# A change to a kernel

A Trainium2 kernel in raw Bass. Each change is traced through the code before it is run; then its result is given, and at the end why.

## The inputs

From the reference program:

~~~python
D_MODEL = 2048
BATCH = 1
SEQ = 256
DEPTH = 1
DEC_BATCH = 8
DEC_SEQ = 8
PAST_LEN = 256
PAGE_SIZE = 128
F32 = jnp.float32
N_META = 16
RMS_EPS = 1e-6
M_H = 4
M_DK = 128
M_DV = 256
M_CHUNK = 64
F_BIAS_INIT = 3.0
A_H = 8
A_DH = 128
IDX_H = 16
IDX_D = 64
TOPK_MAX = 256
Q_BLOCK = 128
REL_BUCKETS = 32
REL_MAX_DIST = 128
PEER_H = 8
PEER_DQ = 256
N_KEYS = 128
N_EXPERTS = N_KEYS * N_KEYS
PEER_TOPK = 16
PEER_BLOCK = 128
IN_SPLITS = (M_H * M_DK, M_H * M_DK, M_H * M_DV, M_H * M_DV, M_H, M_H,
             A_H * A_DH, A_H * A_DH, A_H * A_DH, IDX_H * IDX_D, IDX_D, IDX_H)
P_IN = sum(IN_SPLITS)
MIX = M_H * M_DV + A_H * A_DH
kernel_name = 'mlstm_dsa_peer_hybrid_step'
_drawn_inputs = setup_inputs
def setup_inputs(seed: int = 0) -> dict:
    key = jax.random.key(seed)
    ks = jax.random.split(key, 24)
    n_pages = PAST_LEN // PAGE_SIZE
    n_used = DEC_BATCH * n_pages
    n_pool = n_used + max(1, n_used // 4)
    def nrm(k, shape, s):
        return jax.random.normal(k, shape, F32) * s
    page_table = jax.random.permutation(ks[8], n_pool)[:n_used].reshape(DEC_BATCH, n_pages).astype(jnp.int32)
    return {
        'x_prompt': nrm(ks[0], (BATCH, SEQ, D_MODEL), 1.0),
        'x_sample': nrm(ks[1], (DEC_BATCH, DEC_SEQ, D_MODEL), 1.0),
        'cache_k': nrm(ks[2], (DEPTH, n_pool, PAGE_SIZE, A_H, A_DH), 1.0),
        'cache_v': nrm(ks[3], (DEPTH, n_pool, PAGE_SIZE, A_H, A_DH), 1.0),
        'cache_kidx': nrm(ks[4], (DEPTH, n_pool, PAGE_SIZE, IDX_D), 1.0),
        'state_C': nrm(ks[5], (DEPTH, DEC_BATCH, M_H, M_DK, M_DV), 0.1),
        'state_n': nrm(ks[6], (DEPTH, DEC_BATCH, M_H, M_DK), 0.1),
        'state_m': nrm(ks[7], (DEPTH, DEC_BATCH, M_H), 1.0),
        'page_table': page_table,
        'meta_tokens': nrm(ks[9], (N_META, D_MODEL), 1.0),
        'rel_bias': nrm(ks[10], (REL_BUCKETS, A_H), 0.5),
        'final_norm_g': 1.0 + nrm(ks[11], (D_MODEL,), 0.02),
        'norm1_g': 1.0 + nrm(ks[12], (DEPTH, D_MODEL), 0.02),
        'w_in': nrm(ks[13], (DEPTH, D_MODEL, P_IN), D_MODEL ** -0.5),
        'b_i': nrm(ks[14], (DEPTH, M_H), 0.1),
        'b_f': F_BIAS_INIT + nrm(ks[15], (DEPTH, M_H), 0.1),
        'mh_norm_g': 1.0 + nrm(ks[16], (DEPTH, M_H * M_DV), 0.02),
        'w_out': nrm(ks[17], (DEPTH, MIX, D_MODEL), MIX ** -0.5),
        'norm2_g': 1.0 + nrm(ks[18], (DEPTH, D_MODEL), 0.02),
        'peer_wq': nrm(ks[19], (DEPTH, D_MODEL, PEER_H * PEER_DQ), D_MODEL ** -0.5),
        'peer_k1': nrm(ks[20], (DEPTH, PEER_H, N_KEYS, PEER_DQ // 2), (PEER_DQ // 2) ** -0.5),
        'peer_k2': nrm(ks[21], (DEPTH, PEER_H, N_KEYS, PEER_DQ // 2), (PEER_DQ // 2) ** -0.5),
        'peer_u': nrm(ks[22], (DEPTH, N_EXPERTS, D_MODEL), D_MODEL ** -0.5),
        'peer_v': nrm(ks[23], (DEPTH, N_EXPERTS, D_MODEL), PEER_H ** -0.5),
    }
def setup_inputs(seed=0):
    import zlib
    import numpy as np
    out = dict(_drawn_inputs(seed))
    spreads = {}
    factors = {'final_norm_g': 8.423, 'b_f': 8.0, 'mh_norm_g': 3.107, 'norm2_g': 3.274}
    for name, (base, spread) in spreads.items():
        noise = np.random.default_rng([zlib.crc32(name.encode()), seed]).standard_normal(out[name].shape)
        drawn = base * np.exp(spread * noise) if base else spread * noise
        out[name] = __import__('jax').numpy.asarray(drawn.astype(out[name].dtype))
    for name, factor in factors.items():
        out[name] = (out[name] * factor).astype(out[name].dtype)
    return out
~~~

## The kernel

This version passes the check below. Parts that the changes do not touch are left out, as marked.

~~~python
from contextlib import ExitStack
import numpy as np
import concourse.bass as bass
from concourse import mybir
ALU = mybir.AluOpType
ACT = mybir.ActivationFunctionType
F32 = mybir.dt.float32
I32 = mybir.dt.int32
U32 = mybir.dt.uint32
FR = mybir.dt.float32r
AX_X = mybir.AxisListType.X
P = 128
D = 2048
KC = D // P
META, SEQ, SB, ST = 16, 256, 8, 8
TP = META + SEQ
TS = SB * ST
T = TP + TS
N = SEQ + TS
MH, DK, DV = 4, 128, 256
AH, DH = 8, 128
IH, ID = 16, 64
TOPK_P = 64
PAST, PAGE = 256, 128
TOPK_S = (PAST + ST) // 4
KS = PAST + ST
# ... lines 27 to 35 left out
J_MQ, J_MK, J_MV, J_MO, J_AQ, J_AK, J_AV, J_IQ = 0, 4, 8, 16, 24, 32, 40, 48
NJ = 56
# ... lines 38 to 81 left out
    at, packed, col = {}, [], 0
    for name, a in out.items():
        at[name] = (col, a.shape)
# ... lines 85 to 87 left out
def plan_jobs():
    jobs = []
# ... lines 90 to 93 left out
    jobs += [("nat", i, q) for i in range(4) for q in range(7)]
    jobs += [("cols",), ("wcol",), ("n0",), ("bias", 0), ("bias", 1)]
    for h in range(MH):
        jobs += [("mR", h)] + [("mS", h, j) for j in range(3)]
        jobs += [("mN", h, 0), ("mN", h, 1), ("mC", h)]
        jobs += [("mT", h, 0), ("mT", h, 1)]
    for h in range(MH):
        jobs += [("sR", h), ("sW", h), ("sS", h), ("sN", h), ("sT", h)]
        jobs += [("sC", h, b) for b in range(SB)]
    jobs += [("nout",)]
    jobs += [("bt", h) for h in range(AH)] + [("bs",)]
    for i in range(2):
        jobs += [("ix", i, h) for h in range(IH)]
        for h in range(AH + 1):
# ... lines 108 to 120 stand in the diff
    jobs += [(("wo", 0, d), d) for d in range(4)] + [(("xt", 0, q), q) for q in range(4)]
    jobs += [(("wq", 0, d), d) for d in range(4)] + query_jobs(0)
    jobs += pair_jobs("wo") + [(("xt", t, q), q) for t in (1, 2) for q in range(4)]
    jobs += pair_jobs("wq") + query_jobs(1) + query_jobs(2)
    order, home, turn, used = {}, {}, {}, [0] * 8
    for n, (key, b) in enumerate(jobs):
        order[key], home[key], turn[key] = n, b, used[b]
        used[b] += 1
    return order, home, turn
def build(nc, a, o, consts, const_at):
# ... lines 131 to 133 left out
    def at(name, offset, shape, dt=F32):
        return nc.alloc_sbuf_tensor_at(name, shape, dt, offset=base + offset, align_bytes=4)
# ... lines 136 to 147 left out
    def tail_sync(sp, out):
        def half_read(r):
            part, row = r // (2 * KC), r % (2 * KC)
            key = ("wo", "wq")[part % 2]
            k, f = (row // 2, row % 2) if part < 2 else (row % KC, row // KC)
            if k == KC - 1:
                take(sp, (key, 0 if part < 2 else 2, 2 * f + 1))
# ... lines 155 to 162 left out
                sp.dma_start(wk[r % NW][:], w[P * k:P * k + P, HD * f:HD * f + HD]).then_inc(wk_in[r % NW], 16)
        def broadcast(dst, src, done):
# ... lines 165 to 172 stand in the diff
            sp.dma_start(h1[2][TS * n:TS * n + TS, :], xs).then_inc(S["xr_in"], 16)
        broadcast(g2, a["norm2_g"][0], "g2_in")
# ... lines 175 to 183 left out
    def tail_tensor(pe, open_bank, close, flip):
# ... lines 185 to 200 left out
        def product(part, lhs, beside):
            key = ("wo", "wq")[part % 2]
            if part < 2:
                outs = [open_bank((key, 0, d)) for d in range(4)]
# ... lines 205 to 214 left out
            for f in range(2):
                outs = [[open_bank((key, t, 2 * f + d)) for d in range(2)] for t in (1, 2)]
# ... lines 217 to 227 left out
        def project(g, beside):
# ... lines 229 to 248 left out
            for t in tiles:
                for q, what in ((0, "qt"), (1, "qt"), (0, "pS"), (2, "qt"), (1, "pS"), (3, "qt"), (2, "pS"), (3, "pS")):
                    b = open_bank((what, t, q))
                    evacuated(pe, (("wq" if what == "qt" else "qt"), t, q))
                    for n in range(4):
                        part = slice((4 * q + n) * P, (4 * q + n + 1) * P)
                        if what == "qt":
                            mm = flip(b[:, n * P:(n + 1) * P], qqn[t][:, part], P)
                        else:
                            mm = pe.matmul(b[:, n * P:(n + 1) * P], x2T[t][:, 4 * q + n, :], kT12[:, 4 * q + n, :], start=True, stop=True)
# ... lines 259 to 265 stand in the diff
            point[0] += 1
            while done[0] < rounds_by(point[0]) - 1:
# ... lines 268 to 273 left out
    def tail_scalar(act, link):
        def exp_gate(t, h):
            act.wait_ge(S["best_done"], PH * t + h + 1)
            nc.scalar.activation(gate[t][:, h, :], gate[t][:, h, :], ACT.Exp, accum_out=gsum[t][:, h:h + 1]).then_inc(S["gate_exp"], 1)
# ... lines 278 to 377 left out
    def tail_vector(dve, link):
# ... lines 379 to 391 left out
        def head_step(t, h, u):
# ... lines 393 to 409 left out
            else:
                key_of(1)
                nc.vector.scalar_tensor_tensor(expert[t][:, PK * h:PK * h + PK], slot[:, 0, :], float(NK), slot[:, 1, :], ALU.mult, ALU.add).then_inc(S["e_done"], 1)
# ... lines 413 to 423 left out
        def diagonal(r):
# ... lines 425 to 430 left out
            nc.vector.tensor_scalar(diag[r % ND][:, 0:COLS[t]], src, dots[t % 2][:, j:j + 1], weight[:, j:j + 1], ALU.mult, ALU.mult).then_inc(S["diag_done"], 1)
        def row_mean(t):
# ... lines 433 to 435 left out
            nc.vector.tensor_scalar(ssq[0:w, 0:1], yst[0:w, 0:1], 1.0 / D, EPS, ALU.mult, ALU.add).then_inc(S["sums_ms"], 1)
# ... lines 437 to 445 left out
        def one_dot(r):
# ... lines 447 to 449 left out
            nc.vector.tensor_tensor_reduce(u, u, x2n[t][:], 1.0, 0.0, ALU.mult, ALU.add, dots[t % 2][:, j:j + 1]).then_inc(S["dot_done"], 1)
# ... lines 451 to 456 left out
        def project(g, beside):
# ... lines 458 to 475 left out
            for t in tiles:
                link(nc.vector.tensor_reduce(nst[t][:, 5:6], nst[t][:, 0:4], AX_X, ALU.add))
                ins = nc.vector.tensor_scalar(nst[t][:, 4:5], nst[t][:, 5:6], 1.0 / D, EPS, ALU.mult, ALU.add)
# ... lines 479 to 482 left out
            for t in tiles:
                link(nc.vector.reciprocal(nst[t][:, 5:6], nst[t][:, 4:5]))
                for q in range(4):
                    part = slice(512 * q, 512 * q + 512)
                    nc.vector.scalar_tensor_tensor(x2n[t][:, part], h1[t][:, part], nst[t][:, 5:6], g2[:, part], ALU.mult, ALU.mult).then_inc(S["x2n_done"], 1)
# ... lines 488 to 495 stand in the diff
        ins.then_inc(S["mix_dup"], 1)
# ... lines 497 to 528 left out
    with ctx:
# ... lines 530 to 536 left out
        PR = 29696
        CH = T * 4
        projT = at("projT", PR, [P, NJ, T])
        xnat = at("xnat", PR, [P, 3, D])
        WR = PR + NJ * CH
# ... lines 542 to 544 left out
        mixC = at("mixC", WR + 33024 + 16384, [P, KC, TS])
        mix = (mixA, mixB, mixC)
        NR = WR + 33024 + KC * CH
        mv_nat = at("mv_nat", NR, [P, 4, MH, DV + 1])
        av_nat = at("av_nat", NR + 16448, [P, 4, AH * DH])
# ... lines 550 to 560 left out
        def const(name):
            c, shape = const_at[name]
            return c1[0:shape[0], c - NC0:c - NC0 + shape[1]]
# ... lines 564 to 575 left out
        ikT = at("ikT", rows + 10 * CH, [P, T])
# ... lines 577 to 586 left out
        pages = at("pages", small + 40, [1, SB * 2], I32)
# ... lines 588 to 601 left out
        MX = WR + 33024
# ... lines 603 to 605 left out
        nki = at("nki", MX + 8320, [P, 4, ID])
        bt = at("bt", WR, [P, AH, BTW])
        bt_raw = at("bt_raw", NR, [P, AH, BTW])
        bs_raw = at("bs_raw", NR + 12800, [AH * ST, KS])
        score = at("score", AV, [P, TP])
        keep = at("keep", AV + 1088, [P, TP])
        top8 = at("top8", AV + 2176, [P, 8])
        relu = [at(f"relu{s}", AV + 2208 + s * 1088, [P, TP]) for s in range(3)]
        logit = [at(f"logit{s}", AV + 5472 + s * 1088, [P, TP]) for s in range(2)]
# ... lines 615 to 637 stand in the diff
        wk = [at(f"wk{n}", 100352 + 4096 * n, [P, HD]) for n in range(NW)]
        TK = 124928
# ... lines 640 to 669 left out
        rb_dram = nc.dram_tensor("rb_dram", (AH, RW), F32).ap()
        bank_free = [sem(f"bank_free{i}") for i in range(8)]
        mm_ready = sem("mm_ready")
        S = {n: sem(n) for n in (
            "const_in", "ki_sent", "v_sent", "m_sent", "nsa_done", "attn_done", "small_in", "x_in",
            "ws_in", "ws_hi", "ws_lo", "gate_rows", "bhot_in", "bt_in", "act_step", "vec_step", "square", "square_used",
            "rnorm_sqrt", "rnorm_done", "xn_done", "xnh_done", "xnl_done", "w_hi", "w_lo", "w_in0", "w_in1",
# ... lines 677 to 683 stand in the diff
            "dot_done", "gelu_done", "diag_done", "acc_done", "sums_sq", "sums_ms", "sums_rms", "y_done", "gf_in",
        )}
        row_in = [sem(f"row_in{n}") for n in range(NG)]
        wk_in = [sem(f"wk_in{n}") for n in range(NW)]
        def take(eng, key):
            eng.wait_ge(mm_ready, JOB[key] + 1)
            return bank[HOME[key]]
        def give(ins, key):
            return ins.then_inc(bank_free[HOME[key]], 1)
        def evacuated(eng, key):
            eng.wait_ge(bank_free[HOME[key]], TURN[key] + 1)
        def banks_idle(eng, key, which=range(8)):
            for b in which:
                n = sum(1 for k in JOB if HOME[k] == b and JOB[k] <= JOB[key])
                if n > 0:
                    eng.wait_ge(bank_free[b], n)
# ... lines 700 to 709 left out
        def _(sp):
            def out(dst, src):
                outs_sent[0] += 1
                sp.dma_start(dst, src).then_inc(S["out_sent"], 16)
# ... lines 714 to 730 left out
            sp.dma_start(c1[:], consts[:, NC0:NC0 + c1.shape[1]]).then_inc(S["small_in"], 16)
# ... lines 732 to 734 left out
            sp.dma_start(pages[:], a["page_table"].rearrange("b g -> (b g)").rearrange("(a n) -> a n", a=1)).then_inc(S["small_in"], 16)
# ... lines 736 to 744 left out
            def rows_out(name, i, c=None):
                c0_, w_ = NAT[i]
                if i < 3:
                    dst = o[f"{name}_prompt"][0, 0]
                    dst = dst.rearrange("t h d -> t (h d)") if name != "kidx" else dst
                    dst = dst[c0_:c0_ + w_]
                else:
                    dst = o[f"{name}_sample"][0].rearrange("b t h d -> (b t) (h d)") if name != "kidx" \
                        else o[f"{name}_sample"][0].rearrange("b t d -> (b t) d")
                if c is not None:
                    dst = dst[:, c:c + 512]
                return dst
            evacuated(sp, ("natki",))
            for i, (_, w_) in enumerate(NAT):
                sp.dma_start(rows_out("kidx", i), nki[0:w_, i, :]).then_inc(S["ki_sent"], 16)
            for i, (_, w_) in enumerate(NAT):
                evacuated(sp, ("nat", i, 3))
                evacuated(sp, ("nat", i, 2))
                sp.dma_start(rows_out("v", i), av_nat[0:w_, i, :]).then_inc(S["v_sent"], 16)
# ... lines 764 to 787 left out
            sp.dma_start(o["m_prompt"][0].rearrange("a h -> h a"), mrow[:, TP - 1:TP], allow_slow_non_contiguous=True).then_inc(S["m_sent"], 16)
            sp.dma_start(o["m_sample"][0].rearrange("b h -> h b"),
                         mrow[:, TP:T].rearrange("h (b t) -> h b t", t=ST)[:, :, ST - 1], allow_slow_non_contiguous=True).then_inc(S["m_sent"], 16)
# ... lines 791 to 797 left out
            src = bass.AP(tensor=rb_dram.tensor, offset=rb_dram.offset, ap=[[1, P], [RW, AH], [1, BTW]])
            sp.dma_start(bt_raw[:], src).then_inc(S["bt_in"], 16)
# ... lines 800 to 824 stand in the diff
        def _(pe):
            def open_bank(key):
                if TURN[key]:
                    pe.wait_ge(bank_free[HOME[key]], TURN[key])
                return bank[HOME[key]]
            def close(mm):
                mm.then_inc(mm_ready, 1)
            def flip(out_, in_, rows):
                return pe.transpose(out_, in_, ident[0:rows, 0:rows])
            def norm_sum(key, turn, width, squares_):
                b = open_bank(key)
# ... lines 836 to 970 left out
            for i in range(2):
# ... lines 972 to 976 left out
                for h in range(AH + 1):
                    if h < AH:
                        b = open_bank(("aL", i, h))
                        close(pe.matmul(b[:, 0:TP], projT[:, J_AQ + h, t0:t0 + P], projT[:, J_AK + h, 0:TP], start=True, stop=True))
                    if h >= 1:
                        k = i * AH + h - 1
                        b = open_bank(("aP", i, h - 1))
                        pe.wait_ge(S["prob_done"], k + 1)
                        for j in range(3):
                            c, w = NAT[j]
                            mm = flip(b[0:w, j * P:(j + 1) * P], logit[k % 2][:, c:c + w], P)
                        close(mm)
                        b = open_bank(("aO", i, h - 1))
                        evacuated(pe, ("aP", i, h - 1))
                        for j in range(3):
                            w = NAT[j][1]
# ... lines 993 to 1009 stand in the diff
                    pe.wait_ge(S["wz_done"], 1)
# ... lines 1011 to 1052 stand in the diff
            steps = [0]
            def link(ins):
                steps[0] += 1
                ins.then_inc(S["act_step"], 1)
                act.wait_ge(S["act_step"], steps[0])
            def square_all(turn, src, squares_, ready):
                for c in range(KC):
# ... lines 1060 to 1062 left out
                    nc.scalar.activation(squares_[c % 2][:, 0:src.shape[2]], src[:, c, :], ACT.Square).then_inc(S["square"], 1)
            def root(key, turn, width):
                evacuated(act, key)
                nc.scalar.activation(rnorm[:, 0:width], rnorm[:, 0:width], ACT.Sqrt).then_inc(S["rnorm_sqrt"], 1)
            def loop_copy(n, dst):
                first, iters, width = w_first[n], w_parts[n][2], dst.shape[2]
                def high(i, c):
# ... lines 1070 to 1072 left out
                    nc.scalar.copy(wh[n][c % 2][:], wring[c // 2][:, :, P * (c % 2):P * (c % 2) + P]).then_inc(S["w_hi"], 1)
# ... lines 1074 to 1092 left out
            for k in range(KC):
                act.wait_ge(S["xn_done"], k + 1)
                nc.scalar.copy(xnh[:, k, :], xnT[:, k, :]).then_inc(S["xnh_done"], 1)
# ... lines 1096 to 1098 left out
            for n in range(2):
                act.wait_ge(S["proj_mm"], 4 + 4 * 13 + 3 + n)
                nc.scalar.copy(wh[0][n][:, :, 0:SM_W[n]], wring[0][:, :, P * n:P * n + SM_W[n]]).then_inc(S["ws_hi"], 1)
# ... lines 1102 to 1110 left out
            nc.scalar.activation(tmp[:], tmp[:], ACT.Ln, bias=1.0).then_inc(S["gates_ln"], 1)
# ... lines 1112 to 1115 left out
            for i, (_, w) in enumerate(NAT):
                for q in (2, 3, 4, 5):
# ... lines 1118 to 1120 left out
                    dst = av_nat[0:w, i, (q - 2) * 512:(q - 1) * 512] if q < 4 else natk[q % 2][0:w, :]
# ... lines 1122 to 1124 left out
            nc.scalar.activation(wrow[:, TP:T], wrow[:, TP:T], ACT.Exp).then_inc(S["rows_exp"], 1)
            for h in range(MH):
                evacuated(act, ("mR", h))
                nc.scalar.activation(decay[:, 0:2, :], decay[:, 0:2, :], ACT.Exp)
                nc.scalar.activation(decay[0:META, 2, :], decay[0:META, 2, :], ACT.Exp).then_inc(S["decay_done"], 1)
# ... lines 1130 to 1132 left out
            for h in range(MH):
                evacuated(act, ("sR", h))
                nc.scalar.activation(decay[0:TS, 0, 0:TS], decay[0:TS, 0, 0:TS], ACT.Exp).then_inc(S["decay_done"], 1)
                act.wait_ge(S["ssq"], 2 * MH + h + 1)
                nc.scalar.activation(st[0:TS, 4:5], st[0:TS, 4:5], ACT.Sqrt).then_inc(S["rms"], 1)
            for i in range(2):
                for h in range(IH):
# ... lines 1140 to 1145 left out
                    give(nc.scalar.activation(relu[k % 3][:], b[:, 0:TP], ACT.Relu), ("ix", i, h))
                for h in range(AH):
                    k = i * AH + h
                    act.wait_ge(S["logit_done"], k + 1)
                    nc.scalar.activation(logit[k % 2][:], logit[k % 2][:], ACT.Exp, bias=st[:, k % 2:k % 2 + 1],
                                         accum_out=st[:, 2 + k % 2:3 + k % 2]).then_inc(S["exp_done"], 1)
                    b = take(act, ("aP", i, h))
                    nc.scalar.copy(probT[k % 2][:, 0:2, :], b[:, 0:2 * P].rearrange("p (n w) -> p n w", n=2))
                    give(nc.scalar.copy(probT[k % 2][0:META, 2, :], b[0:META, 2 * P:3 * P]), ("aP", i, h))
# ... lines 1155 to 1182 stand in the diff
            evacuated(pool, ("gi",))
            evacuated(pool, ("gcols",))
            nc.gpsimd.memset(mv_nat[:, :, :, DV:DV + 1], 1.0).then_inc(S["ones_set"], 1)
# ... lines 1186 to 1196 stand in the diff
            steps = [0]
            def link(ins):
                steps[0] += 1
                ins.then_inc(S["vec_step"], 1)
                dve.wait_ge(S["vec_step"], steps[0])
            def mean(key, turn, width):
                b = take(dve, key)
                give(nc.vector.tensor_scalar(rnorm[:, 0:width], b[:, 0:width], 1.0 / D, EPS, ALU.mult, ALU.add), key)
                dve.wait_ge(S["rnorm_sqrt"], turn + 1)
                nc.vector.reciprocal(rnorm[:, 0:width], rnorm[:, 0:width]).then_inc(S["rnorm_done"], 1)
                dve.wait_ge(S["rnorm_done"], turn + 1)
            def loop_copy(n, dst):
                first, iters, width = w_first[n], w_parts[n][2], dst.shape[2]
# ... lines 1210 to 1289 left out
                give(nc.vector.tensor_copy(brow[:, n * (RW // 2):(n + 1) * (RW // 2)], b[0:AH, 0:RW // 2]), ("bias", n))
            def head_output(b, rows_, i, e, turn, key, ht):
# ... lines 1292 to 1299 left out
                nc.vector.tensor_scalar(s2, s2, 1.0 / DV, EPS, ALU.mult, ALU.add).then_inc(S["ssq"], 1)
                dve.wait_ge(S["rms"], turn)
                link(nc.vector.reciprocal(s0, s2))
                nc.vector.tensor_scalar(ht[0:rows_, :], ht[0:rows_, :], s0, None, ALU.mult).then_inc(S["hn"], 1)
# ... lines 1304 to 1379 left out
            give(nc.vector.tensor_copy(biasS[:], b[0:AH * ST, 0:KS]), ("bs",))
            for i in range(2):
# ... lines 1382 to 1397 left out
                for h in range(AH + 1):
                    if h < AH:
# ... lines 1400 to 1403 left out
                        give(nc.vector.scalar_tensor_tensor(logit[k % 2][:], b[:, 0:TP], scale_a, bt[:, h, P - P * i:P - P * i + TP], ALU.mult, ALU.add), ("aL", i, h))
# ... lines 1405 to 1407 left out
                    if h:
                        k = i * AH + h - 1
                        dve.wait_ge(S["exp_done"], k + 1)
# ... lines 1411 to 1422 stand in the diff
            take(dve, ("aO", 1, AH - 1))
            evacuated(dve, ("wrep",))
# ... lines 1425 to 1430 stand in the diff
            left = TOPK_S
            while left > 0:
                link(nc.vector.max(top8S[:], scoreS[:]))
                if left < 8:
                    link(nc.vector.memset(top8S[:, left:8], GONE))
                link(nc.vector.match_replace(scoreS[:], top8S[:], scoreS[:], GONE))
# ... lines 1437 to 1446 stand in the diff
                        take(dve, ("sP", q - 2))
                    b = take(dve, ("sL", q))
# ... lines 1449 to 1457 stand in the diff
       "peer_wq", "peer_k1", "peer_k2", "peer_u", "peer_v"]
OUTS = [("y_prompt", (1, SEQ, D)), ("y_sample", (SB, ST, D)),
        ("k_prompt", (1, 1, TP, AH, DH)), ("v_prompt", (1, 1, TP, AH, DH)), ("kidx_prompt", (1, 1, TP, ID)),
        ("C_prompt", (1, 1, MH, DK, DV)), ("n_prompt", (1, 1, MH, DK)), ("m_prompt", (1, 1, MH)),
        ("k_sample", (1, SB, ST, AH, DH)), ("v_sample", (1, SB, ST, AH, DH)), ("kidx_sample", (1, SB, ST, ID)),
        ("C_sample", (1, SB, MH, DK, DV)), ("n_sample", (1, SB, MH, DK)), ("m_sample", (1, SB, MH))]
def kernel(**inputs):
    import concourse.bacc as bacc
    from concourse.bass_utils import run_bass_kernel_spmd
    nc = bacc.Bacc("TRN2", target_bir_lowering=False, num_devices=1)
# ... lines 1468 to 1474 stand in the diff
    for name, shape in OUTS:
        o[name] = nc.dram_tensor(f"out_{name}", shape, F32, kind="ExternalOutput").ap()
    w = arrays["in_w_in"][0]
    small = np.zeros((D, SM), w.dtype)
    small[:, 0:ID] = small[:, ID:2 * ID] = w[:, C_IK:C_IK + ID]
    small[:, P:P + MH] = w[:, C_IG:C_IG + MH]
    small[:, P + 32:P + 32 + MH] = w[:, C_FG:C_FG + MH]
    small[:, P + 64:P + 64 + IH] = w[:, C_IW:C_IW + IH]
    arrays["in_w_small"] = small
# ... lines 1484 to 1489 stand in the diff
    const_at, packed = constants()
    arrays["in_constants"] = packed
    consts = nc.dram_tensor("in_constants", packed.shape, F32, kind="ExternalInput").ap()
    build(nc, a, o, consts, const_at)
    r = run_bass_kernel_spmd(nc, [arrays], core_ids=[0])
    return tuple(r.results[0][f"out_{name}"] for name, _ in OUTS)
~~~

## The check

Each version is built for the chip and then run in the instruction-level simulator with its race detector on. The run must end, and the outputs must be finite and agree with the reference within bounds. A version can fail by a data race, a semaphore race, a deadlock, NaN or inf, wrong values, a read of memory that it has not written, or a refusal by the build. The simulator fills memory that was never written with NaN and refuses most reads of bytes that still belong to an earlier tile.

## Change 1, to the kernel above

~~~diff
--- before.py
+++ after.py
@@ -108,13 +108,15 @@
             jobs += [("aL", i, h)] if h < AH else []
             jobs += [("aP", i, h - 1), ("aO", i, h - 1)] if h else []
     jobs += [("wrep",)]
-    for b in range(SB):
-        jobs += [("cki", b), ("sI", b)]
-    jobs += [("sScore",)]
-    for b in range(SB):
-        jobs += [("sK", b, q) for q in range(4)]
-        jobs += [("sL", b), ("sP", b), ("sO", b)]
+    jobs += [("sI", b) for b in range(SB)] + [("sScore",)]
     jobs = [(key, n % 8) for n, key in enumerate(jobs)]
+    lane = 0
+    for q in range(SB + 2):
+        for key, at_ in (("sL", q), ("sP", q - 1)):
+            if 0 <= at_ < SB:
+                jobs.append(((key, at_), lane % 6))
+                lane += 1
+    jobs += [(("sO", 0), 6), (("sO", 1), 7), (("sT2",), 0)]
     query_jobs = lambda t: [(("qt", t, 0), 0), (("qt", t, 1), 1), (("pS", t, 0), 2), (("qt", t, 2), 3), (("pS", t, 1), 0),
                             (("qt", t, 3), 1), (("pS", t, 2), 2), (("pS", t, 3), 3)]
     pair_jobs = lambda key: [((key, t, 2 * f + d), 2 * (t - 1) + d) for f in range(2) for t in (1, 2) for d in range(2)]
@@ -165,8 +167,7 @@
             sp.dma_start(dst[:], bass.AP(tensor=src.tensor, offset=src.offset, ap=[[0, P], [1, D]])).then_inc(S[done], 16)
         xp, xs = a["x_prompt"][0], a["x_sample"].rearrange("b t d -> (b t) d")
         yp, ys = o["y_prompt"][0], o["y_sample"].rearrange("b t d -> (b t) d")
-        for q in range(SB):
-            evacuated(sp, ("sO", q))
+        evacuated(sp, ("sT2",))
         for t in range(2):
             sp.dma_start(h1[t][:], xp[P * t:P * t + P]).then_inc(S["xr_in"], 16)
         for n in range(2):
@@ -259,7 +260,7 @@
                     close(mm)
                     if what == "pS":
                         beside()
-        banks_idle(pe, ("sO", SB - 1))
+        banks_idle(pe, ("sT2",))
         project(0, lambda: None)
         point, done = [0], [0]
         def beside():
@@ -488,8 +489,7 @@
             beside()
             for _ in range(2 * len(tiles) + 2 * KC + 1 + 4 * len(tiles)):
                 beside()
-        for q in range(SB):
-            evacuated(dve, ("sO", q))
+        evacuated(dve, ("sT2",))
         link(nc.vector.tensor_tensor(ident2[:], ident[:, 0:TS], ident[:, TS:P], ALU.add))
         for n in range(2):
             ins = nc.vector.tensor_copy(mix2[:, :, TS * n:TS * n + TS], mixC[:])
@@ -615,23 +615,22 @@
         probT = [at(f"probT{s}", AV + 7648 + s * 1536, [P, 3, P]) for s in range(2)]
         SI = PR + 16384
         iqz = at("iqz", SI, [P, SB, P])
-        kin = [at(f"kin{s}", SI + 4096 + s * 1024, [P, 2, P]) for s in range(2)]
-        kiT = [at(f"kiT{s}", SI + 6144 + s * 1056, [P, KS]) for s in range(2)]
-        reluS = at("reluS", NR, [P, SB, KS])
-        wz = at("wz", SI + 10368, [P, SB * (TS + ST)])
-        kpage = [at(f"kpage{s}", NR + s * 8192, [P, 2, AH * DH]) for s in range(2)]
+        kiT = at("kiT", SI + 4096, [P, SB, KS])
+        reluS = at("reluS", NR + 8448, [P, SB, KS])
+        wz = at("wz", SI + 12544, [P, SB * (TS + ST)])
+        kT = [at(f"kT{s}", o_, [P, AH, KS]) for s, o_ in enumerate((NR, WR + 12800))]
+        pz = at("pz", NR + 16896, [P, 3, AH, 2 * TS - ST])
         vpage = [at(f"vpage{s}", PR + s * 8192, [P, 2, AH * DH]) for s in range(2)]
         vnew = [at(f"vnew{s}", NR + 32832 + s * 4096, [ST, AH * DH]) for s in range(2)]
-        kT = at("kT", WR + 12800, [P, AH, PAST])
         qpad = at("qpad", AV, [P, SB, AH * (TS + ST)])
-        SW = NR + 16448
+        SW = PR + J_AQ * CH
         scoreS = at("scoreS", SW, [TS, KS])
         keepS = at("keepS", SW + 1056, [TS, KS])
         biasS = at("biasS", rows + 4 * CH, [AH * ST, KS])
         top8S = at("top8S", SW + 3168, [TS, 8])
         logitS = [at(f"logitS{s}", SW + 3200 + s * 1056, [AH * ST, KS]) for s in range(2)]
-        probS = [at(f"probS{s}", SW + 5312 + s * 768, [P, 3, AH * ST]) for s in range(2)]
-        stS = at("stS", SW + 6848, [AH * ST, 4])
+        stS = at("stS", SW + 5312, [AH * ST, 4])
+        outS = at("outS", SW + 5344, [TS, AH * DH])
         h1 = [at(f"h1_{n}", 8192 + 8192 * n, [P, D]) for n in range(3)]
         rows_in = [at(f"rows_in{n}", 32768 + 16384 * n, [P, 2 * D]) for n in range(NG)]
         diag = [at(f"diag{n}", 98304 + 512 * n, [P, P]) for n in range(ND)]
@@ -677,7 +676,7 @@
             "proj_mm", "proj_lo", "proj_hi", "gates", "gates_ln", "rows_done", "rows_exp", "ones_set",
             "decay_done", "kw_done", "hn", "ssq", "rms", "cout_sent", "c_in0", "c_in1", "c_sent0", "c_sent1",
             "qz_zero", "kwz_done", "natk_sent0", "natk_sent1", "out_sent", "row_sent", "relu_used", "logit_done",
-            "exp_done", "prob_done", "iqz_zero", "iqz_done", "kin_in0", "kin_in1", "wz_done", "keepS_done",
+            "exp_done", "prob_done", "iqz_zero", "iqz_done", "ki_in", "iqz_half", "sO_done", "pz_zero", "knew_done", "wz_done", "keepS_done",
             "qpad_zero", "qpad_done", "k_in0", "k_in1", "v_in0", "v_in1", "logitS_done", "expS_done", "probS_done",
             "best_done", "gate_exp", "e_done", "wk_used", "xr_in", "g2_in", "keys_in", "norm_sq", "norm_ms", "norm_rms",
             "x2n_done", "mix_dup", "c_rows",
@@ -800,25 +799,29 @@
             for h in range(AH):
                 src = bass.AP(tensor=rb_dram.tensor, offset=rb_dram.offset + RW * h + 8, ap=[[1, ST], [1, KS]])
                 sp.dma_start(bs_raw[ST * h:ST * h + ST], src).then_inc(S["bt_in"], 16)
-            page = [sp.value_load(pages[0:1, n:n + 1], min_val=0, max_val=a["cache_k"].shape[1] - 1) for n in range(2 * SB)]
+            page = [sp.value_load(pages[0:1, n:n + 1], min_val=0, max_val=a["cache_v"].shape[1] - 1) for n in range(2 * SB)]
+            def load_keys(b):
+                for g in range(2):
+                    sp.dma_start(kT[b % 2][:, :, P * g:P * g + P], a["keys_t"][page[2 * b + g]]).then_inc(S[f"k_in{b % 2}"], 16)
+            def load_values(b):
+                for g in range(2):
+                    sp.dma_start(vpage[b % 2][:, g, :], a["cache_v"][0, page[2 * b + g]].rearrange("t h d -> t (h d)")).then_inc(S[f"v_in{b % 2}"], 16)
+                sp.dma_start(vnew[b % 2][:], av_nat[ST * b:ST * b + ST, 3, :]).then_inc(S[f"v_in{b % 2}"], 16)
             for b in range(SB):
-                s = b % 2
-                if b >= 2:
-                    evacuated(sp, ("cki", b - 2))
                 for g in range(2):
-                    for c in range(2):
-                        sp.dma_start(kin[s][:, g, c * ID:(c + 1) * ID], a["cache_kidx"][0, page[2 * b + g]])\
-                            .then_inc(S[f"kin_in{s}"], 16)
-            evacuated(sp, ("sScore",))
-            for b in range(SB):
-                s = b % 2
-                if b >= 2:
-                    evacuated(sp, ("sK", b - 2, 3))
-                    evacuated(sp, ("sO", b - 2))
-                for g in range(2):
-                    sp.dma_start(kpage[s][:, g, :], a["cache_k"][0, page[2 * b + g]].rearrange("t h d -> t (h d)")).then_inc(S[f"k_in{s}"], 16)
-                    sp.dma_start(vpage[s][:, g, :], a["cache_v"][0, page[2 * b + g]].rearrange("t h d -> t (h d)")).then_inc(S[f"v_in{s}"], 16)
-                sp.dma_start(vnew[s][:], av_nat[ST * b:ST * b + ST, 3, :]).then_inc(S[f"v_in{s}"], 16)
+                    sp.dma_start(kiT[:, b, P * g:P * g + P], a["kidx_t"][page[2 * b + g]]).then_inc(S["ki_in"], 16)
+            sp.wait_ge(S["m_sent"], 32)
+            evacuated(sp, ("bs",))
+            load_keys(0)
+            load_keys(1)
+            evacuated(sp, ("aO", 1, AH - 1))
+            load_values(0)
+            load_values(1)
+            for b in range(2, SB):
+                take(sp, ("sL", b - 2))
+                load_keys(b)
+                sp.wait_ge(S["sO_done"], b - 1)
+                load_values(b)
             tail_sync(sp, out)
             sp.wait_ge(S["out_sent"], 16 * outs_sent[0])
         @block.tensor
@@ -993,17 +996,10 @@
                             mm = pe.matmul(b[:, 0:P], av_nat[0:w, j, DH * (h - 1):DH * h], probT[k % 2][0:w, j, :], start=(j == 0), stop=(j == 2))
                         close(mm)
             close(pe.matmul(open_bank(("wrep",))[:, 0:TS], const("spread_h"), iwT[:, TP:T], start=True, stop=True))
+            pe.wait_ge(S["ki_in"], 16 * 2 * SB)
+            pe.wait_ge(S["iqz_done"], 1)
             for q in range(SB):
-                b = open_bank(("cki", q))
-                pe.wait_ge(S[f"kin_in{q % 2}"], 64 * (q // 2 + 1))
-                for g in range(2):
-                    mm = flip(b[:, g * P:(g + 1) * P], kin[q % 2][:, g, :], P)
-                close(mm)
-                b = open_bank(("sI", q))
-                pe.wait_ge(S["iqz_done"], 1)
-                evacuated(pe, ("cki", q))
-                pe.matmul(b[:, 0:PAST], iqz[:, q, :], kiT[q % 2][:, 0:PAST], start=True, stop=True)
-                close(pe.matmul(b[:, PAST:KS], iqz[:, q, :], ikT[:, TP + ST * q:TP + ST * (q + 1)], start=True, stop=True))
+                close(pe.matmul(open_bank(("sI", q))[:, 0:KS], iqz[:, q, :], kiT[:, q, :], start=True, stop=True))
             b = open_bank(("sScore",))
             for q in range(SB):
                 if q == 0:
@@ -1011,42 +1007,48 @@
                 evacuated(pe, ("sI", q))
                 mm = pe.matmul(b[0:TS, 0:KS], wz[:, q * TS:(q + 1) * TS], reluS[:, q, :], start=(q == 0), stop=(q == SB - 1))
             close(mm)
-            for q in range(SB):
-                for n in range(4):
-                    b = open_bank(("sK", q, n))
+            outs = [open_bank(("sO", n)) for n in range(2)]
+            pe.wait_ge(S["qpad_done"], 1)
+            for q in range(SB + 2):
+                if q < SB:
+                    b = open_bank(("sL", q))
                     pe.wait_ge(S[f"k_in{q % 2}"], 32 * (q // 2 + 1))
-                    for e in range(2):
-                        h = 2 * n + e
+                    pe.wait_ge(S["knew_done"], q + 1)
+                    pick = const("pick_b")[:, q * AH * ST:(q + 1) * AH * ST]
+                    rows_ = b[0:AH * ST, 0:KS]
+                    for h in range(AH):
+                        pe.matmul(rows_, qpad[:, q, h * AH * ST:(h + 1) * AH * ST], kT[q % 2][:, h, :], start=(h == 0), stop=False)
+                    pe.wait_ge(S["keepS_done"], 1)
+                    close(pe.matmul(rows_, pick, keepS[:], start=False, stop=True))
+                if 1 <= q <= SB:
+                    b = open_bank(("sP", q - 1))
+                    pe.wait_ge(S["probS_done"], q)
+                    for j, (c, w) in enumerate(((0, P), (P, P), (PAST, ST))):
+                        mm = flip(b[0:w, j * AH * ST:(j + 1) * AH * ST], logitS[(q - 1) % 2][:, c:c + w], AH * ST)
+                    close(mm)
+                if q >= 2:
+                    n = q - 2
+                    evacuated(pe, ("sP", n))
+                    pe.wait_ge(S[f"v_in{n % 2}"], 48 * (n // 2 + 1))
+                    for h in range(AH):
+                        dst = outs[h // 4][0:TS, DH * (h % 4):DH * (h % 4) + DH]
                         for g in range(2):
-                            mm = flip(b[:, (2 * e + g) * P:(2 * e + g + 1) * P], kpage[q % 2][:, g, h * DH:(h + 1) * DH], P)
-                    close(mm)
-                b = open_bank(("sL", q))
-                pe.wait_ge(S["qpad_done"], 1)
-                pick = const("pick_b")[:, q * AH * ST:(q + 1) * AH * ST]
-                rows_ = b[0:AH * ST]
-                for h in range(AH):
-                    if h % 2 == 0:
-                        evacuated(pe, ("sK", q, h // 2))
-                    lhs = qpad[:, q, h * AH * ST:(h + 1) * AH * ST]
-                    pe.matmul(rows_[:, 0:PAST], lhs, kT[:, h, :], start=(h == 0), stop=False, skip_group_check=True)
-                    pe.matmul(rows_[:, PAST:KS], lhs, projT[:, J_AK + h, TP + ST * q:TP + ST * (q + 1)],
-                              start=False, stop=False, skip_group_check=True)
-                pe.wait_ge(S["keepS_done"], 1)
-                close(pe.matmul(rows_[:, 0:KS], pick, keepS[:], start=False, stop=True, skip_group_check=True))
-                b = open_bank(("sP", q))
-                pe.wait_ge(S["probS_done"], q + 1)
-                for j, (c, w) in enumerate(((0, P), (P, P), (PAST, ST))):
-                    mm = flip(b[0:w, j * AH * ST:(j + 1) * AH * ST], logitS[q % 2][:, c:c + w], AH * ST)
-                close(mm)
-                b = open_bank(("sO", q))
-                evacuated(pe, ("sP", q))
-                pe.wait_ge(S[f"v_in{q % 2}"], 48 * (q // 2 + 1))
-                for h in range(AH):
-                    cols = slice(ST * h, ST * h + ST)
-                    for g in range(2):
-                        pe.matmul(b[:, cols], vpage[q % 2][:, g, h * DH:(h + 1) * DH], probS[q % 2][:, g, cols], start=(g == 0), stop=False)
-                    mm = pe.matmul(b[:, cols], vnew[q % 2][:, h * DH:(h + 1) * DH], probS[q % 2][0:ST, 2, cols], start=False, stop=True)
-                close(mm)
+                            pe.matmul(dst, pz[:, g, h, TS - ST - ST * n:2 * TS - ST - ST * n], vpage[n % 2][:, g, h * DH:(h + 1) * DH],
+                                      start=(n == 0 and g == 0 and h % 4 == 0), stop=False, skip_group_check=True)
+                        mm = pe.matmul(dst, pz[0:ST, 2, h, TS - ST - ST * n:2 * TS - ST - ST * n], vnew[n % 2][:, h * DH:(h + 1) * DH],
+                                       start=False, stop=(n == SB - 1), skip_group_check=True)
+                        if n == SB - 1 and h == 3:
+                            close(mm)
+                    if n < SB - 1:
+                        mm.then_inc(S["sO_done"], 1)
+                    else:
+                        close(mm)
+            b = open_bank(("sT2",))
+            for n in range(2):
+                evacuated(pe, ("sO", n))
+            for h in range(AH):
+                mm = flip(b[:, h * TS:(h + 1) * TS], outS[:, h * DH:(h + 1) * DH], TS)
+            close(mm)
             tail_tensor(pe, open_bank, close, flip)
         @block.scalar
         def _(act):
@@ -1155,28 +1157,26 @@
                     b = take(act, ("aO", i, h))
                     give(nc.scalar.copy(mix[i][:, AH + h, :], b[:, 0:P]), ("aO", i, h))
             for q in range(SB):
-                b = take(act, ("cki", q))
-                if q >= 2:
-                    evacuated(act, ("sI", q - 2))
-                give(nc.scalar.copy(kiT[q % 2][:, 0:PAST], b[:, 0:PAST]), ("cki", q))
                 b = take(act, ("sI", q))
                 give(nc.scalar.activation(reluS[:, q, :], b[:, 0:KS], ACT.Relu), ("sI", q))
-            act.wait_ge(S["m_sent"], 32)
-            for q in range(SB):
-                for n in range(4):
-                    b = take(act, ("sK", q, n))
-                    if q and n == 0:
-                        take(act, ("sL", q - 1))
-                    give(nc.scalar.copy(kT[:, 2 * n:2 * n + 2, :], b[:].rearrange("p (h t) -> p h t", h=2)), ("sK", q, n))
-                act.wait_ge(S["logitS_done"], q + 1)
-                nc.scalar.activation(logitS[q % 2][:], logitS[q % 2][:], ACT.Exp, bias=stS[:, q % 2:q % 2 + 1],
-                                     accum_out=stS[:, 2 + q % 2:3 + q % 2]).then_inc(S["expS_done"], 1)
-                b = take(act, ("sP", q))
-                nc.scalar.copy(probS[q % 2][:, 0:2, :], b[:, 0:2 * AH * ST].rearrange("p (n w) -> p n w", n=2))
-                give(nc.scalar.copy(probS[q % 2][0:ST, 2, :], b[0:ST, 2 * AH * ST:3 * AH * ST]), ("sP", q))
-                b = take(act, ("sO", q))
-                give(nc.scalar.copy(mixC[:, AH:2 * AH, ST * q:ST * (q + 1)], b[:, 0:AH * ST].rearrange("p (h t) -> p h t", h=AH)),
-                     ("sO", q))
+            act.wait_ge(S["pz_zero"], 1)
+            for q in range(SB + 1):
+                if q < SB:
+                    act.wait_ge(S["logitS_done"], q + 1)
+                    nc.scalar.activation(logitS[q % 2][:], logitS[q % 2][:], ACT.Exp, bias=stS[:, q % 2:q % 2 + 1],
+                                         accum_out=stS[:, 2 + q % 2:3 + q % 2]).then_inc(S["expS_done"], 1)
+                if q:
+                    n = q - 1
+                    b = take(act, ("sP", n))
+                    if n:
+                        act.wait_ge(S["sO_done"], n)
+                    nc.scalar.copy(pz[:, 0:2, :, TS - ST:TS], b[:, 0:2 * AH * ST].rearrange("p (n h t) -> p n h t", n=2, h=AH))
+                    give(nc.scalar.copy(pz[0:ST, 2, :, TS - ST:TS], b[0:ST, 2 * AH * ST:3 * AH * ST].rearrange("p (h t) -> p h t", h=AH)), ("sP", n))
+            for n in range(2):
+                b = take(act, ("sO", n))
+                give(nc.scalar.copy(outS[:, 512 * n:512 * n + 512], b[0:TS, :]), ("sO", n))
+            b = take(act, ("sT2",))
+            give(nc.scalar.copy(mixC[:, AH:2 * AH, :], b[:].rearrange("p (h t) -> p h t", h=AH)), ("sT2",))
             tail_scalar(act, link)
         @block.gpsimd
         def _(pool):
@@ -1186,11 +1186,28 @@
             evacuated(pool, ("nat", 3, 3))
             nc.gpsimd.memset(qz[:], 0.0).then_inc(S["qz_zero"], 1)
             evacuated(pool, ("nout",))
-            nc.gpsimd.memset(iqz[:], 0.0)
-            nc.gpsimd.memset(wz[:], 0.0).then_inc(S["iqz_zero"], 1)
-            pool.wait_ge(S["iqz_done"], 1)
+            nc.gpsimd.memset(wz[:], 0.0)
+            nc.gpsimd.memset(iqz[:], 0.0).then_inc(S["iqz_zero"], 1)
+            pool.wait_ge(S["iqz_zero"], 1)
+            for n in range(2):
+                rows_ = slice(ID * n, ID * n + ID)
+                for c in range(IH // 2):
+                    ins = nc.gpsimd.tensor_copy(iqz[rows_, :, (2 * c + n) * ST:(2 * c + n + 1) * ST],
+                                                projT[rows_, J_IQ + c, TP:T].rearrange("p (b t) -> p b t", t=ST))
+                ins.then_inc(S["iqz_half"], 1)
+                pool.wait_ge(S["iqz_half"], n + 1)
+            nc.gpsimd.tensor_copy(kiT[:, :, PAST:KS], ikT[:, TP:T].rearrange("p (b t) -> p b t", t=ST)).then_inc(S["iqz_done"], 1)
             pool.wait_ge(S["attn_done"], 1)
+            nc.gpsimd.memset(pz[:], 0.0).then_inc(S["pz_zero"], 1)
             nc.gpsimd.memset(qpad[:], 0.0).then_inc(S["qpad_zero"], 1)
+            pool.wait_ge(S["qpad_zero"], 1)
+            for h in range(AH):
+                ins = nc.gpsimd.tensor_copy(qpad[:, :, (TS + ST) * h:(TS + ST) * h + ST], projT[:, J_AQ + h, TP:T].rearrange("p (b t) -> p b t", t=ST))
+            ins.then_inc(S["qpad_done"], 1)
+            for q in range(SB):
+                if q >= 2:
+                    take(pool, ("sL", q - 2))
+                nc.gpsimd.tensor_copy(kT[q % 2][:, :, PAST:KS], projT[:, J_AK:J_AK + AH, TP + ST * q:TP + ST * q + ST]).then_inc(S["knew_done"], 1)
             tail_pool(pool)
         @block.vector
         def _(dve):
@@ -1411,12 +1428,6 @@
                         link(nc.vector.reciprocal(st[:, 4 + k % 2:5 + k % 2], st[:, 2 + k % 2:3 + k % 2]))
                         nc.vector.tensor_scalar(logit[k % 2][:], logit[k % 2][:], st[:, 4 + k % 2:5 + k % 2], None, ALU.mult).then_inc(S["prob_done"], 1)
             dve.wait_ge(S["iqz_zero"], 1)
-            for e in range(2):
-                rows_ = slice(ID * e, ID * e + ID)
-                for c in range(IH // 2):
-                    ins = nc.vector.tensor_copy(iqz[rows_, :, (2 * c + e) * ST:(2 * c + e + 1) * ST],
-                                                projT[rows_, J_IQ + c, TP:T].rearrange("p (b t) -> p b t", t=ST))
-            ins.then_inc(S["iqz_done"], 1)
             b = take(dve, ("wrep",))
             give(nc.vector.tensor_tensor(n_block(wz), b[:, 0:TS].rearrange("p (b t) -> p b t", t=ST),
                                          const("same_t").rearrange("p (b t) -> p b t", t=ST), ALU.mult), ("wrep",))
@@ -1425,6 +1436,7 @@
             dve.sem_inc(S["wz_done"], 1)
             dve.sem_inc(S["attn_done"], 1)
             dve.wait_ge(S["v_sent"], 64)
+            dve.wait_ge(S["qpad_done"], 1)
             b = take(dve, ("sScore",))
             give(nc.vector.tensor_tensor(scoreS[:], b[0:TS, 0:KS], const("causal_s"), ALU.add), ("sScore",))
             evacuated(dve, ("sScore",))
@@ -1437,10 +1449,6 @@
                 left -= 8
             link(nc.vector.tensor_scalar(keepS[:], scoreS[:], -2.0e38, NEG, ALU.is_gt, ALU.mult))
             nc.vector.tensor_tensor(keepS[:], keepS[:], const("causal_s"), ALU.add).then_inc(S["keepS_done"], 1)
-            dve.wait_ge(S["qpad_zero"], 1)
-            for h in range(AH):
-                ins = nc.vector.tensor_copy(qpad[:, :, (TS + ST) * h:(TS + ST) * h + ST], projT[:, J_AQ + h, TP:T].rearrange("p (b t) -> p b t", t=ST))
-            ins.then_inc(S["qpad_done"], 1)
             for q in range(SB + 1):
                 if q < SB:
                     if q >= 2:
@@ -1449,9 +1457,11 @@
                     give(nc.vector.scalar_tensor_tensor(logitS[q % 2][:], b[0:AH * ST, 0:KS], scale_a, biasS[:], ALU.mult, ALU.add), ("sL", q))
                     evacuated(dve, ("sL", q))
                     nc.vector.tensor_reduce(stS[:, q % 2:q % 2 + 1], logitS[q % 2][:], AX_X, ALU.max, negate=True).then_inc(S["logitS_done"], 1)
-                    dve.wait_ge(S["expS_done"], q + 1)
-                    link(nc.vector.reciprocal(top8S[:, 0:1], stS[:, 2 + q % 2:3 + q % 2]))
-                    nc.vector.tensor_scalar(logitS[q % 2][:], logitS[q % 2][:], top8S[:, 0:1], None, ALU.mult).then_inc(S["probS_done"], 1)
+                if q:
+                    n = q - 1
+                    dve.wait_ge(S["expS_done"], q)
+                    link(nc.vector.reciprocal(top8S[:, n % 2:n % 2 + 1], stS[:, 2 + n % 2:3 + n % 2]))
+                    nc.vector.tensor_scalar(logitS[n % 2][:], logitS[n % 2][:], top8S[:, n % 2:n % 2 + 1], None, ALU.mult).then_inc(S["probS_done"], 1)
             tail_vector(dve, link)
 INS = ["x_prompt", "x_sample", "cache_k", "cache_v", "cache_kidx", "state_C", "state_n", "state_m", "page_table",
        "meta_tokens", "rel_bias", "final_norm_g", "norm1_g", "w_in", "b_i", "b_f", "mh_norm_g", "w_out", "norm2_g",
@@ -1468,7 +1478,7 @@
     arrays, a, o = {}, {}, {}
     for name in INS:
         arrays[f"in_{name}"] = np.ascontiguousarray(inputs[name])
-        if name in ("peer_k1", "peer_k2", "peer_u", "peer_v"):
+        if name in ("cache_k", "cache_kidx", "peer_k1", "peer_k2", "peer_u", "peer_v"):
             continue
         dt = mybir.dt.from_np(arrays[f"in_{name}"].dtype)
         a[name] = nc.dram_tensor(f"in_{name}", arrays[f"in_{name}"].shape, dt, kind="ExternalInput").ap()
@@ -1484,6 +1494,11 @@
     a["w_small"] = nc.dram_tensor("in_w_small", small.shape, F32, kind="ExternalInput").ap()
     arrays["in_peer_uv"] = np.concatenate([arrays.pop("in_peer_u")[0], arrays.pop("in_peer_v")[0]], 1)
     a["peer_uv"] = nc.dram_tensor("in_peer_uv", arrays["in_peer_uv"].shape, F32, kind="ExternalInput").ap()
+    arrays["in_keys_t"] = np.ascontiguousarray(arrays.pop("in_cache_k")[0].transpose(0, 3, 2, 1))
+    kidx = arrays.pop("in_cache_kidx")[0].transpose(0, 2, 1)
+    arrays["in_kidx_t"] = np.ascontiguousarray(np.concatenate([kidx, kidx], 1))
+    for name in ("keys_t", "kidx_t"):
+        a[name] = nc.dram_tensor(f"in_{name}", arrays[f"in_{name}"].shape, F32, kind="ExternalInput").ap()
     keys = np.stack([arrays.pop("in_peer_k1")[0], arrays.pop("in_peer_k2")[0]], 1)
     arrays["in_keys"] = np.ascontiguousarray(keys.transpose(3, 0, 1, 2).reshape(P, 2 * PH * NK))
     a["keys"] = nc.dram_tensor("in_keys", arrays["in_keys"].shape, F32, kind="ExternalInput").ap()
~~~

### Trace

1. Hunks in order.
 - Jobs: `cki` and `sK` go. `sL`/`sP` are interleaved over banks 0-5, `sO` 0/1 sit on banks 6/7, and `sT2` is on bank 0.
 - Tail sync, tensor and vector: they wait on `sT2` instead of every `sO`.
 - Buffers: `kin`, `kpage` and `probS` go. `kiT` holds all samples, `reluS` moves to NR+8448, `wz` moves, `kT` becomes two, `pz` and `outS` are new, and `SW` moves onto the AQ chunks.
 - Semaphores: `ki_in`, `iqz_half`, `sO_done`, `pz_zero`, `knew_done`.
 - SP: pretransposed keys are loaded, with new waits.
 - PE: no key flips; `sO` accumulates over samples.
 - ACT: `reluS` without `kiT` copies, `pz` copies, `outS`, `sT2`. The `m_sent` wait leaves ACT.
 - Pool: `iqz`, `kiT` tail, `pz` memset, `qpad`, new-key copies.
 - DVE: loses the `iqz`/`qpad` copies, waits `qpad_done`, and its softmax is skewed by one.
 - Host: `keys_t` and `kidx_t`.

2. Job order against PE order. The list gives sL0, sL1, sP0, sL2, sP1 … sL7, sP6, sP7, sO0, sO1, sT2. PE at q issues `sL` q then `sP` q-1. The last `sO` trip closes bank 6 at h=3 and bank 7 at h=7, then `sT2`. The counts on `mm_ready` match, and at q=9 neither `sL` nor `sP` exists in either place.

3. Does the interleave lock up? PE at q=1 needs `probS_done` 1. DVE at q=1 handles sL1, then prob 0, which needs `expS_done` 1 from ACT's first trip. PE at q=2 does sL2 (needs `load_keys(2)`, after `take(sp, ("sL", 0))`), sP1, then sO for n=0 and `sO_done`=1. ACT's copy for n=1 waits `sO_done` 1, and SP's `load_values(2)` waits `b - 1` = 1. For q=5, `load_keys(5)` follows `load_values(4)`, which needs `sO_done` 3, raised in PE's trip q=4. At the end n=7 needs `sO_done` 7, raised in q=8. There is no cycle.

4. PSUM accumulation in `sO`. The one start per bank is at n=0, g=0, h%4==0. The Trainium skill's PSUM page says it clears the bank's bits over the written quadrants, and later unwritten columns overwrite. Heads 1-3 and 5-7 use disjoint columns, so their first write overwrites and the rest add. Banks 6 and 7 are used by no `sL`/`sP`, whose lane is mod 6. The sums hold.

5. `pz` windows. The width is 120, with data at 56:64. n=0 takes 56:120, data in columns 0:8. n=3 takes 32:96, data in 24:32. n=7 takes 0:64, data in 56:64. The third block is read on partitions 0:8 against `vnew` of 8 rows. The result rows are 8n+t, as `outS` and `sT2` need: 8 heads × 64 = 512 fp32, one bank.

6. Host layouts. `transpose(0, 3, 2, 1)` turns pool, page, head, dim into pool, dim, head, page, so each page is [128, 8, 128], matching `kT[:, :, 128g:...]`. `kidx` is doubled to 128 rows, as `iqz` uses halves. Both shapes agree.

7. Addresses. CH=1344, PR=29696, WR=104960, NR=104960+33024+21504=159488, SI=46080.
 - `iqz` 46080-50176, `kiT` 50176-58624, `wz` 58624-60928, `SW` 61952 to 71392 (end of `outS`); the AQ chunks end at 72704.
 - `kT0` NR..NR+8448, `reluS` NR+8448..NR+16896, `pz` NR+16896..NR+28416 (3·8·120·4=11520).
 - `av_nat` NR+16448..NR+32832; block 3 starts at NR+28736.
 The new buffers do not collide with one another, and block 3, the source of `vnew`, is spared.

8. `SW` over AQ. Does DVE overwrite queries still needed? `aL` matmuls precede `take(dve, ("aO", 1, AH - 1))`, and Pool's `qpad` copies are closed by `dve.wait_ge(S["qpad_done"], 1)` before `scoreS` is written.

9. `iqz` copies. `pool.wait_ge(S["iqz_zero"], 1)` follows the memset, and `iqz_done` sits on the last copy. `kiT` columns 256:264 come from Pool and 0:256 from SP, both awaited by PE (`ki_in` 256). These reads are covered. `kiT` and `wz` reach up to chunk 23 of the MO chunks. Pool waits on `nout`; SP's wait stands in lines left out.

10. `kT1` at WR+12800..WR+21248 is loaded after `m_sent` and `bs`. The place of `rows` and `iwT` is in omitted lines, so this stays unresolved. `kT0` over `bt_raw` is closed by `evacuated(sp, ("bs",))`, since PE read the bias tiles earlier.

11. `pz` over `av_nat` blocks 0, 1, 2. Who reads those? PE in `aO`, closed by `attn_done`, and SP's output DMAs: `sp.dma_start(rows_out("v", i), av_nat[0:w_, i, :]).then_inc(S["v_sent"], 16)`. Their end is known by `v_sent` reaching 64. Pool's whole queue is printed: `gi`, `gcols`, `nat` 3 3, `nout`, `iqz_zero`, `iqz_half`, `attn_done`, then `nc.gpsimd.memset(pz[:], 0.0)`. No `v_sent` is among them.

12. Does `attn_done` carry it? DVE does `dve.sem_inc(S["attn_done"], 1)` and only afterwards `dve.wait_ge(S["v_sent"], 64)`. That wait protected the old `scoreS` at NR+16448, which DVE itself wrote. It stands after the increment, so Pool inherits nothing. The skill's DMA page states that DMA completion is not FIFO per issuing engine, so later SP loads that PE has awaited do not prove the reads ended. An earlier wait in omitted SP, ACT or DVE lines would help, yet nothing printed shows one.

13. `reluS` for q=7 spans NR+15840..NR+16896 and so covers the first 448 bytes of `av_nat` block 0. ACT writes it after `take(act, ("sI", q))`. PE's chain to sI7 runs through `ki_in`, `iqz_done` and attention, none of which is `v_sent`. The old `reluS` at NR ended at NR+8448 and did not touch it. This is a second unordered write over the same DMA read.

14. Weighing. Schedule, accumulation, windows and layouts hold. The values are likely right in time, since the v DMAs were issued long before, but ordering is what the race detector tests. The forecast is a data race between the value output DMAs reading `av_nat` and either ACT's last `reluS` write or Pool's `pz` memset. The doubt is a hidden earlier `v_sent` wait.

Verdict before the run: it fails with a data race (chance of passing: 23 in 100).

### Result

The version passed the check. It also gave the right result on a Trainium2 chip.

## Why change 1 passed

A near version failed with a data race:

~~~text
RaceCondition: Single-core race (core 0)
WRITE(kT0_132) without proper synchronization with prior op READ(bt_raw_116) which is PE instruction #3132, but this WRITE is only synchronized with PE instructions through #3131. The current op is SDMA packets on HWDGE queue of SP (qSPDynamicHW) engines 0,1,2,3,4,5,6,7,8,9,10,11,12,13,14,15 (#105 on engine 0).
Prior Instruction I-2118 :  PE Matmult wait:S[bank_free3]>=17 out=[dt.float32@bank3_set:[[512, 128], [1, 400]]] in=[dt.float32@bt_raw_116_set:[[3200, 128], [1, 400]], dt.float32@c1_73_set+2856:[[3048, 128], [1, 128]]] start_tensor_calc=True stop_tensor_calc=True tile_size=(128, 128) tile_position=(0, 0)  update:S[mm_ready]++1
[cut]
~~~

From that version to this one:

~~~diff
--- before.py
+++ after.py
@@ -812,4 +812,5 @@
                     sp.dma_start(kiT[:, b, P * g:P * g + P], a["kidx_t"][page[2 * b + g]]).then_inc(S["ki_in"], 16)
             sp.wait_ge(S["m_sent"], 32)
+            evacuated(sp, ("bs",))
             load_keys(0)
             load_keys(1)
~~~

The riskiest placement is `kT[0]` at `NR`: 8448 bytes over `bt_raw`, 12800 bytes at the same address. SP loads it early, before sample attention. The deciding rule comes from the code and the message: a DMA write must be ordered after the last PE read of those bytes. `evacuated(sp, ("bs",))` does this. The `bs` job comes after every `("bt", h)` job, its bank is released only by DVE's copy into `biasS`, and the skill's TensorE page says matmuls complete in program order. So SP is past all reads of `bt_raw`.

The near version differs only by lacking that line. `sp.wait_ge(S["m_sent"], 32)` remained, but it says nothing about the bias tiles. The message names a write of `kT0_132` by an SP DMA against PE #3132, a matmul reading 400 columns of `bt_raw_116`, with SP ordered only through #3131. Offset 0, row step 3200 and width 400 fit head 0's tile, the first bias read.

In the kernel before the change, `kpage[0]` also lay at `NR`, but `evacuated(sp, ("sScore",))`, a still later job, stood ahead of its load. This change removed that wait, so the new line carries the protection. The version passed the simulator and also gave the right result on the chip.

The trace in hindsight. The forecast was wrong. Step 10 had closed the real risk with the right line; steps 12 and 13 made the false finding. Step 12 took "completion is not FIFO per issuing engine" to mean that later SP loads prove nothing. The skill's DMA page gives that for a later k = 1 DMA, and says a semaphore increment lands only after every earlier write of the same SDMA engine. A later SP DMA on all 16 engines, awaited in full, therefore covers the earlier value outputs.

The `kiT` loads have 128 partitions, are issued after `v_sent`'s DMAs, and PE waits `S["ki_in"], 16 * 2 * SB` before any `sI`. That orders `reluS` in step 13. For `pz`, the `bt_raw` load has 128 partitions and is also later; DVE uses `bt` before `attn_done`. PE's wait on `bt_in` is in lines left out, so that chain is likely, not shown. Which chain the race detector accepted is not printed. The overlap counts in steps 7, 11 and 13 are right.

To carry over. When a change moves a DMA load earlier or onto another buffer's bytes, name the last reader of those bytes and find the wait on the issuing engine that covers it. Before claiming that a later DMA's completion proves nothing about an earlier one issued by the same engine, check how many SDMA engines the later one uses and whether its full count is awaited.
